# A change to a kernel

A Trainium2 kernel in Tile for eight cores. Each change is traced through the code before it is run; then its result is given, and at the end why.

## The inputs

From the reference program:

~~~python
D_MODEL = 1024
BATCH = 1
SEQ = 256
DEPTH = 2
EXPAND = 2
MIX_W = EXPAND * D_MODEL
A_W = MIX_W // 2
B_W = MIX_W - A_W
POOL_WINDOWS = (2, 4, 8, 16)
POOL_GROUPS = len(POOL_WINDOWS)
POOL_CH = A_W // POOL_GROUPS
CONV_K = 31
IN0_W = A_W + 2 * B_W + MIX_W
HEAD_DIM = 64
N_HEADS = D_MODEL // HEAD_DIM
ATT_W = N_HEADS * HEAD_DIM
IN1_W = 4 * ATT_W
MOBA_BLOCK = 256
MOBA_TOPK = 3
Q_CHUNK = 32
N_EVEN = (DEPTH + 1) // 2
N_ODD = DEPTH // 2
EPS = 1e-6
kernel_name = "hybrid_pool_conformer_moba_block"
_drawn_inputs = setup_float32
def setup_float32(seed: int = 0) -> dict:
    key = jax.random.key(0)
    ks = jax.random.split(key, 20)
    f32 = jnp.float32
    nrm = lambda k, shape, scale: jax.random.normal(k, shape, f32) * scale
    return {
        "x": nrm(ks[0], (BATCH, SEQ, D_MODEL), 1.0),
        "norm0_g": 1.0 + nrm(ks[1], (N_EVEN, D_MODEL), 0.05),
        "w_in0": nrm(ks[2], (N_EVEN, D_MODEL, IN0_W), D_MODEL ** -0.5),
        "pool_w": nrm(ks[3], (N_EVEN, POOL_GROUPS, POOL_CH, POOL_CH), POOL_CH ** -0.5),
        "pool_scale": 1.0 + nrm(ks[4], (N_EVEN, A_W), 0.1),
        "conv_w": nrm(ks[5], (N_EVEN, CONV_K, B_W), CONV_K ** -0.5),
        "conv_b": nrm(ks[6], (N_EVEN, B_W), 0.02),
        "cnorm_g": 1.0 + nrm(ks[7], (N_EVEN, B_W), 0.05),
        "cnorm_b": nrm(ks[8], (N_EVEN, B_W), 0.02),
        "w_out0": nrm(ks[9], (N_EVEN, MIX_W, D_MODEL), 0.5 * MIX_W ** -0.5),
        "norm1_g": 1.0 + nrm(ks[10], (N_ODD, D_MODEL), 0.05),
        "w_in1": nrm(ks[11], (N_ODD, D_MODEL, IN1_W), D_MODEL ** -0.5),
        "q_norm_g": 1.0 + nrm(ks[12], (N_ODD, HEAD_DIM), 0.05),
        "k_norm_g": 1.0 + nrm(ks[13], (N_ODD, HEAD_DIM), 0.05),
        "w_out1": nrm(ks[14], (N_ODD, ATT_W, D_MODEL), 0.5 * ATT_W ** -0.5),
    }
def setup_float32(seed=0):
    import zlib
    import numpy as np
    out = dict(_drawn_inputs(seed))
    spreads = {}
    factors = {'norm0_g': 3.293,
     'pool_scale': 3.115,
     'conv_b': 8.0,
     'cnorm_g': 7.703,
     'cnorm_b': 8.0,
     'norm1_g': 6.1,
     'q_norm_g': 8.0,
     'k_norm_g': 8.0}
    for name, (base, spread) in spreads.items():
        noise = np.random.default_rng([zlib.crc32(name.encode()), seed]).standard_normal(out[name].shape)
        drawn = base * np.exp(spread * noise) if base else spread * noise
        out[name] = __import__('jax').numpy.asarray(drawn.astype(out[name].dtype))
    for name, factor in factors.items():
        out[name] = (out[name] * factor).astype(out[name].dtype)
    return out
def setup_inputs():
    return {k: jnp.asarray(v).astype(jnp.bfloat16) for k, v in setup_float32(0).items()}
~~~

## The kernel

This version passes the check below.

~~~python
import numpy as np
import ml_dtypes
from concourse import mybir
import concourse.bass as bass
F16 = mybir.dt.float16
BF = mybir.dt.bfloat16
F32 = mybir.dt.float32
ALU = mybir.AluOpType
ACT = mybir.ActivationFunctionType
AX = mybir.AxisListType
CORES = ("core_a", "core_b", "hbm")
EPS = 1e-6
SC = 16.0
NEG = -1e30
def input_shard_spec():
    return {
        "pool_w": (None, ("core_a", "core_b"), None, "hbm"),
        "pool_scale": (None, CORES),
        "conv_w": (None, None, CORES),
        "conv_b": (None, CORES),
        "cnorm_g": (None, CORES),
        "cnorm_b": (None, CORES),
        "w_out0": (None, None, CORES),
        "norm1_g": (None, CORES),
        "w_out1": (None, None, CORES),
    }
def _constants():
    bf = ml_dtypes.bfloat16
    pool = np.zeros((4, 256, 256), np.float32)
    for g, w in enumerate((2, 4, 8, 16)):
        for t in range(256):
            lo = max(t + 1 - w, 0)
            pool[g, lo:t + 1, t] += 1.0 / (t + 1 - lo)
            pool[g, t, t] -= 1.0
    slopes = np.exp2(-8.0 * np.arange(1, 17, dtype=np.float32) / 16).astype(np.float32)
    ab = slopes[:, None] * np.arange(256, dtype=np.float32)[None, :]
    hi = ab.astype(bf)
    mid = (ab - hi.astype(np.float32)).astype(bf)
    lo_ = (ab - hi.astype(np.float32) - mid.astype(np.float32)).astype(bf)
    row = np.stack([hi, mid, lo_], 0).reshape(3, 8, 512).transpose(1, 0, 2).copy()
    return pool.astype(np.float16), row
def kernel(tc, ins, outs):
    nc = tc.nc
    out = outs[0]
    pool_np, row_np = _constants()
    pm_d = nc.inline_tensor(pool_np, name="cst_pm")
    row_d = nc.inline_tensor(row_np, name="cst_row")
    V, A, P, G, S = nc.vector, nc.scalar, nc.tensor, nc.gpsimd, nc.sync
    with tc.sbuf_pool(name="sb", bufs=1) as sb, tc.psum_pool(name="ps", bufs=7) as pp, \
            tc.psum_pool(name="pw", bufs=1) as pwp:
        def T(shape, dt, name):
            return sb.tile(shape, dt, name=name)
        def PS(shape, dt=F32):
            return pp.tile(shape, dt, name="psum", tag="psum")
        stall = T([128, 8, 4], F32, "stall")
        s1all = T([128, 8, 2], F32, "s1all")
        ya_all = [T([128, 8, 128], F16, f"ya_all{n}") for n in range(2)]
        yb_all = [T([128, 8, 128], F16, f"yb_all{n}") for n in range(2)]
        h1 = [T([128, 8, 128], F16, f"h1_{n}") for n in range(2)]
        y1all = [T([128, 8, 128], F16, f"y1all{n}") for n in range(2)]
        oall = [T([64, 8, 128], BF, f"oall{n}") for n in range(4)]
        bufs = [stall, s1all] + ya_all + yb_all + h1 + y1all + oall
        with tc.collective(replica_groups=[list(range(8))], shared_outs=[b[:] for b in bufs], sems=len(bufs)) as cc, \
                tc.manual_schedule():
            sems = list(cc.sems)
            def gather(dst, src, spread=False):
                r = sems.pop()
                if spread:
                    inc = cc.remote_dma_broadcast_einops(dst[:], src, remote_sem=r, repeat="R (a k) f -> S (R a) k f", sizes={"k": 8})
                else:
                    inc = cc.remote_dma_broadcast_einops(dst[:], src, remote_sem=r, repeat="R p f -> S p R f")
                cc.wait_inc(r, inc, acquire=[dst[:]])
            hs = [slice(0, 128), slice(128, 256)]
            c1 = [slice(0, 1), slice(1, 2)]
            xt = T([128, 2, 1024], BF, "xt")
            xr = ins["x"][0].rearrange("(n p) d -> p n d", p=128)
            S.dma_start(out=xt[:, :, 0:512], in_=xr[:, :, 0:512])
            pid = S.partition_id()
            rows_a = T([8, 128], BF, "rows_a")
            A.dma_start(out=rows_a[:], in_=ins["norm0_g"][0].rearrange("(k p) -> k p", p=128))
            A.dma_start(out=xt[:, :, 512:1024], in_=xr[:, :, 512:1024])
            rows_b = T([31, 128], BF, "rows_b")
            A.dma_start(out=rows_b[:], in_=ins["conv_w"][0])
            A.preload_act_table_set("silu_and_others")
            wrm = T([128, 256], BF, "wrm")
            V.memset(wrm[:], 0.0)
            pdum = pwp.tile([128, 256], F32, name="pdum")
            def warm(n):
                for _ in range(n):
                    P.matmul(pdum[:], lhsT=wrm[:, 0:128], rhs=wrm[:], start=True, stop=True, skip_group_check=True)
            idf = T([128, 128], F32, "idf")
            G.memset(idf[:], 1.0)
            G.affine_select(out=idf[:], in_=idf[:], pattern=[[-1, 128]], compare_op=ALU.is_equal, fill=0.0, base=0, channel_multiplier=1)
            idb = T([128, 128], BF, "idb")
            V.tensor_copy(idb[:], idf[:])
            zi = T([128, 164], F16, "zi")
            V.memset(zi[:], 0.0)
            idh = zi[:, 30:158]
            V.tensor_copy(idh, idf[:])
            id4 = T([128, 32], BF, "id4")
            for q in range(4):
                sl = slice(q * 32, q * 32 + 32)
                V.tensor_copy(id4[sl, :], idf[sl, sl])
            nhalf = T([128, 2], F32, "nhalf")
            V.memset(nhalf[:], -0.5)
            onesf = T([128, 1], F32, "onesf")
            V.memset(onesf[:], 1.0)
            ones3 = T([128, 128], BF, "ones3")
            V.memset(ones3[:], 1.0)
            onesh = T([128, 128], F16, "onesh")
            V.memset(onesh[:], 1.0)
            win = ins["w_in0"][0].rearrange("(k p) (c n) -> p k c n", p=128, c=5)
            wb = T([128, 8, 2, 128], BF, "wb")
            for lo in (0, 4):
                for c in (1, 0):
                    S.dma_start(out=wb[:, lo:lo + 4, c], in_=win[:, lo:lo + 4, 1 + c, bass.ds(pid * 128, 128)])
            wa = T([128, 8, 256], BF, "wa")
            for lo in (0, 4):
                S.dma_start(out=wa[:, lo:lo + 4], in_=win[:, lo:lo + 4, 0, bass.ds((pid // 2) * 256, 256)])
            wz = T([128, 2, 8, 128], BF, "wz")
            pw = T([128, 2, 128], BF, "pw")
            pm = T([128, 2, 256], F16, "pm")
            for j in range(2):
                for lo in (0, 4):
                    S.dma_start(out=wz[:, j, lo:lo + 4], in_=win[:, lo:lo + 4, 3 + j, bass.ds(pid * 128, 128)])
                if j == 0:
                    S.dma_start(out=pw[:], in_=ins["pool_w"][0, 0].rearrange("(p j) e -> p j e", j=2))
                    S.dma_start(out=pm[:], in_=pm_d[bass.ds(pid // 2, 1)].rearrange("o (j p) t -> p (o j) t", p=128))
            wo0 = T([128, 2, 8, 128], BF, "wo0")
            win1 = ins["w_in1"][0].rearrange("(k p) (c n) -> p k c n", p=128, c=4)
            w1 = T([128, 4, 8, 128], BF, "w1")
            wo1 = T([128, 8, 128], BF, "wo1")
            alr = T([128, 512], BF, "alr")
            G.memset(alr[:], 0.0)
            def load_wo0(j):
                S.dma_start(out=wo0[:, j], in_=ins["w_out0"][0, j * 1024:(j + 1) * 1024].rearrange("(p k) d -> p k d", k=8))
            def load_w1(c, lo, n=4, gate=True):
                if gate:
                    V.memset(w1[0:1, c, lo, 0:1], 0.0)
                S.dma_start(out=w1[:, c, lo:lo + n], in_=win1[:, lo:lo + n, c, bass.ds(pid * 128, 128)])
            load_wo0(1)
            S.dma_start(out=alr[0:3, :], in_=row_d[bass.ds(pid, 1)].rearrange("o r k -> r (o k)"))
            load_w1(0, 0, 4, False)
            rows_d = T([1, 128], BF, "rows_d")
            G.dma_start(out=rows_d[:], in_=ins["conv_b"][:, :])
            rows_c = T([6, 128], BF, "rows_c")
            for j, nm_ in enumerate(["cnorm_g", "cnorm_b", "pool_scale", "norm1_g"]):
                G.dma_start(out=rows_c[j:j + 1, :], in_=ins[nm_][:, :])
            for j, nm_ in enumerate(["q_norm_g", "k_norm_g"]):
                G.dma_start(out=rows_c[4 + j:5 + j, :].rearrange("o (h d) -> o h d", h=2), in_=ins[nm_][:, :].unsqueeze(1).to_broadcast([1, 2, 64]))
            warm(11)
            pss = PS([128, 8], BF)
            P.transpose(pss[:], rows_a[:], idb[0:8, 0:8])
            g0 = T([128, 8], F32, "g0")
            V.tensor_scalar(out=g0[:], in0=pss[:], scalar1=1.0 / SC, scalar2=None, op0=ALU.mult)
            ssq = T([128, 2, 2], F32, "ssq")
            junk = T([128, 4, 512], BF, "junk")
            hT = T([128, 8, 256], F16, "hT")
            pst = []
            psw = None
            def evict(k):
                V.tensor_scalar(out=hT[:, k], in0=pst[k // 2][:, k % 2], scalar1=g0[:, k:k + 1], scalar2=None, op0=ALU.mult)
            for d in range(2):
                for k in range(4 * d, 4 * d + 4):
                    if k % 2 == 0:
                        pst.append(PS([128, 2, 256], BF))
                    for n in range(2):
                        P.transpose(pst[k // 2][:, k % 2, hs[n]], xt[:, n, k * 128:(k + 1) * 128], idb[:])
                if d == 0:
                    psw = PS([128, 33])
                    for b in range(4):
                        for q in range(4):
                            P.matmul(psw[32 * q:32 * q + 32, 8 * b:8 * b + 8], lhsT=rows_b[:, 32 * b:32 * b + 32], rhs=idb[0:31, q:q + 29:4], start=True, stop=True, skip_group_check=True)
                for n in range(2):
                    A.activation(junk[:, 2 * d + n], xt[:, n, d * 512:(d + 1) * 512], ACT.Square, scale=1.0 / 256, accum_out=ssq[:, d, n:n + 1])
            P.matmul(psw[:, 32:33], lhsT=rows_d[:], rhs=ones3[0:1, 0:1], start=True, stop=True, skip_group_check=True)
            for k in range(6):
                evict(k)
            ms = T([128, 2], F32, "ms")
            V.scalar_tensor_tensor(out=ms[:], in0=ssq[:, 0], scalar=4 * EPS / (SC * SC), in1=ssq[:, 1], op0=ALU.add, op1=ALU.add)
            evict(6)
            evict(7)
            r0h = T([128, 2], F32, "r0h")
            G.tensor_tensor(out=r0h[:], in0=ms[:], in1=nhalf[:], op=ALU.pow)
            pidg = G.partition_id()
            xc = T([128, 2, 128], BF, "xc")
            G.tensor_copy(xc[:], xt[:, :, bass.ds(pidg * 128, 128)])
            mkq = T([128, 4, 128], BF, "mkq")
            G.memset(mkq[:], 0.0)
            G.affine_select(out=mkq[:, 2:4], in_=mkq[:, 2:4], pattern=[[0, 2], [1, 128]], compare_op=ALU.is_ge, fill=NEG, base=0, channel_multiplier=-1)
            mqk = T([128, 2, 2, 128], BF, "mqk")
            G.memset(mqk[:], 0.0)
            G.affine_select(out=mqk[:, :, 1], in_=mqk[:, :, 1], pattern=[[0, 2], [-1, 128]], compare_op=ALU.is_ge, fill=NEG, base=0, channel_multiplier=1)
            w4 = T([128, 8, 4], BF, "w4")
            cbias = T([128, 1], F32, "cbias")
            V.tensor_copy(w4[:].rearrange("p i b -> p b i"), psw[:, 0:32].rearrange("p (b i) -> p b i", b=4))
            V.tensor_copy(cbias[:], psw[:, 32:33])
            dg = T([128, 32, 32], BF, "dg")
            def diag(lo, hi):
                V.tensor_tensor(out=dg[:, lo:hi], in0=id4[:].unsqueeze(1).to_broadcast([128, hi - lo, 32]), in1=w4[:].rearrange("p i b -> p (i b)")[:, lo:hi].unsqueeze(2).to_broadcast([128, hi - lo, 32]), op=ALU.mult)
            pbb = [PS([128, 2, 128]) for n in range(2)]
            for k in range(4):
                for n in range(2):
                    P.matmul(pbb[n][:], lhsT=hT[:, k, hs[n]], rhs=wb[:, k], start=(k == 0), stop=False, skip_group_check=True)
            for c in (1, 0):
                for k in range(4, 8):
                    for n in range(2):
                        P.matmul(pbb[n][:, c], lhsT=hT[:, k, hs[n]], rhs=wb[:, k, c], start=False, stop=(k == 7), skip_group_check=True)
            pu = [PS([128, 284]) for b in range(4)]
            diag(0, 32)
            th = T([128, 2, 128], F32, "th")
            uT = T([128, 2, 128], F16, "uT")
            zir = T([128, 2, 164], F16, "zir")
            for n in range(2):
                A.activation(th[:, n], pbb[n][:, 1], ACT.Tanh, scale=r0h[:, c1[n]])
                V.tensor_scalar(out=zir[:, n], in0=zi[:], scalar1=r0h[:, c1[n]], scalar2=None, op0=ALU.mult)
            for n in range(2):
                V.scalar_tensor_tensor(out=uT[:, n], in0=th[:, n], scalar=1.0, in1=pbb[n][:, 0], op0=ALU.add, op1=ALU.mult)
            psa = []
            def aproj(j, lo, hi):
                if lo == 0:
                    psa.append(PS([128, 256]))
                for k in range(lo, hi):
                    P.matmul(psa[j][:], lhsT=wa[:, k, j::2], rhs=hT[:, k], start=(k == 0), stop=(k == 7))
            aproj(0, 0, 4)
            psr = PS([128, 256])
            for n in range(2):
                P.matmul(psr[:, hs[n]], lhsT=onesh[:], rhs=zir[:, n, 30:158], start=True, stop=True)
            warm(1)
            u4 = T([128, 4, 284], F16, "u4")
            for b in range(4):
                for n in range(2):
                    for q in range(4):
                        sl = slice(q, 158) if n == 0 else slice(30, 156 + q)
                        lo = 0 if n == 0 else 158 - q
                        P.matmul(pu[b][32 * q:32 * q + 32, lo:lo + sl.stop - sl.start], lhsT=uT[:, n, 32 * b:32 * b + 32], rhs=zir[:, n, sl], start=True, stop=True, skip_group_check=True)
                if b % 2 == 0:
                    V.tensor_copy(u4[:, b], pu[b][:, 0:284])
                else:
                    A.copy(u4[:, b], pu[b][:, 0:284])
            aproj(0, 4, 8)
            a16 = T([128, 2, 256], F16, "a16")
            A.copy(a16[:, 0], psa[0][:])
            rb = T([128, 256], F32, "rb")
            A.activation(rb[:], psr[:], ACT.Copy, scale=2.0)
            pc = [PS([128, 128]) for n in range(2)]
            for n in range(2):
                for i in range(8):
                    for b in range(4):
                        P.matmul(pc[n][32 * b:32 * b + 32, :], lhsT=dg[:, 4 * i + b], rhs=u4[:, b, 4 * i + n * 128:4 * i + n * 128 + 128], start=(i == 0), stop=(i == 7), skip_group_check=True)
            c16 = T([128, 2, 128], F16, "c16")
            csq = T([128, 2, 128], BF, "csq")
            for n in range(2):
                V.tensor_scalar(out=c16[:, n], in0=pc[n][:], scalar1=cbias[:], scalar2=None, op0=ALU.add)
            A.activation(csq[:, 0], c16[:, 0], ACT.Square)
            V.tensor_tensor(out=csq[:, 1], in0=c16[:, 1], in1=c16[:, 1], op=ALU.mult)
            idb16 = T([128, 128], BF, "idb16")
            V.tensor_scalar(out=idb16[:], in0=idf[:], scalar1=1.0 / SC, scalar2=None, op0=ALU.mult)
            z = T([128, 2, 256], F32, "z")
            sz = T([128, 2, 256], F32, "sz")
            tot = T([128, 2, 2], F32, "tot")
            qv = T([128, 3, 2], F32, "qv")
            vv = T([128, 2], F32, "vv")
            mean = T([128, 2], F32, "mean")
            rs = T([128, 2], F32, "rs")
            ln = T([128, 2, 128], F16, "ln")
            yb = T([128, 2, 128], F32, "yb")
            y = T([128, 2, 256], F16, "y")
            b16 = T([128, 2, 128], F16, "b16")
            psz = {}
            def zproj(j, lo, hi):
                if lo == 0:
                    psz[j] = PS([128, 256])
                for k in range(lo, hi):
                    P.matmul(psz[j][:], lhsT=wz[:, j, k], rhs=hT[:, k], start=(k == 0), stop=(k == 7))
            def zact(j, cols=slice(0, 256)):
                V.tensor_tensor(out=z[:, j, cols], in0=psz[j][:, cols], in1=rb[:, cols], op=ALU.mult)
                A.activation(sz[:, j, cols], z[:, j, cols], ACT.Silu)
            st = T([128, 4], F32, "st")
            pst4 = PS([128, 4])
            def stat(n):
                P.matmul(pst4[:, n:n + 1], lhsT=c16[:, n], rhs=onesh[:, 0:1], start=True, stop=True, skip_group_check=True)
            def statq(n):
                P.matmul(pst4[:, 2 + n:3 + n], lhsT=csq[:, n], rhs=ones3[:, 0:1], start=True, stop=True, skip_group_check=True)
            aproj(1, 0, 4)
            stat(0)
            statq(0)
            stat(1)
            aproj(1, 4, 5)
            statq(1)
            V.tensor_copy(st[:], pst4[:])
            gather(stall, st[:])
            V.memset(wo0[0:1, 0, 0, 0:1], 0.0)
            load_wo0(0)
            load_w1(0, 4)
            load_w1(1, 0)
            load_w1(1, 4, 2)
            aproj(1, 5, 8)
            psv = PS([128, 6], BF)
            P.transpose(psv[:], rows_c[:], idb[0:6, 0:6])
            vec = T([128, 6], F32, "vec")
            V.tensor_copy(vec[:], psv[:])
            cng, cnb, psc, g1, qkg = (T([128, 1], F32, nm) for nm in ("cng", "cnb", "psc", "g1", "qkg"))
            V.tensor_scalar(out=cng[:], in0=vec[:, 0:1], scalar1=32.0, scalar2=None, op0=ALU.mult)
            V.tensor_copy(cnb[:], vec[:, 1:2])
            V.tensor_scalar(out=psc[:], in0=vec[:, 2:3], scalar1=2.0 / SC, scalar2=None, op0=ALU.mult)
            V.tensor_copy(g1[:], vec[:, 3:4])
            V.scalar_tensor_tensor(out=qkg[:], in0=vec[:, 4:5], scalar=0.125, in1=vec[:, 5:6], op0=ALU.mult, op1=ALU.mult)
            A.copy(a16[:, 1], psa[1][:])
            zproj(0, 0, 4)
            psb = [PS([128, 128]) for n in range(2)]
            for n in range(2):
                for j in range(2):
                    P.matmul(psb[n][:], lhsT=a16[:, j, hs[n]], rhs=pw[:, j], start=(j == 0), stop=(j == 1))
                A.activation(b16[:, n], psb[n][:], ACT.Copy, scale=r0h[:, c1[n]])
            zproj(0, 4, 8)
            V.tensor_reduce(out=tot[:].rearrange("p a b -> p (a b)"), in_=stall[:].rearrange("p r f -> p f r"), axis=AX.X, op=ALU.add)
            V.scalar_tensor_tensor(out=qv[:, 0], in0=tot[:, 0], scalar=-1.0 / 1024, in1=tot[:, 0], op0=ALU.mult, op1=ALU.mult)
            V.tensor_scalar(out=qv[:, 1], in0=tot[:, 1], scalar1=-1.0, scalar2=None, op0=ALU.mult)
            V.tensor_scalar(out=qv[:, 2], in0=tot[:, 1], scalar1=1024 * EPS, scalar2=None, op0=ALU.add)
            for n in range(2):
                V.tensor_scalar(out=vv[:, c1[n]], in0=qv[:, 0, c1[n]], scalar1=qv[:, 1, c1[n]], scalar2=qv[:, 2, c1[n]], op0=ALU.max, op1=ALU.add)
            G.tensor_tensor(out=rs[:], in0=vv[:], in1=nhalf[:], op=ALU.pow)
            V.tensor_scalar(out=mean[:], in0=tot[:, 0], scalar1=1.0 / 1024, scalar2=None, op0=ALU.mult)
            pcT = PS([128, 2, 128], F16)
            for n in range(2):
                P.transpose(pcT[:, n], c16[:, n], idh)
            zact(0)
            zproj(1, 0, 3)
            psy = PS([128, 256])
            for n in range(2):
                P.matmul(psy[:], lhsT=b16[:, n], rhs=pm[:, n], start=(n == 0), stop=(n == 1))
            zproj(1, 3, 6)
            def yaout(n):
                V.scalar_tensor_tensor(out=y[:, 0, hs[n]], in0=psy[:, hs[n]], scalar=psc[:], in1=sz[:, 0, hs[n]], op0=ALU.mult, op1=ALU.mult)
                gather(ya_all[n], y[:, 0, hs[n]], True)
            def ybout(n):
                V.scalar_tensor_tensor(out=y[:, 1, hs[n]], in0=yb[:, n], scalar=1.0 / SC, in1=sz[:, 1, hs[n]], op0=ALU.mult, op1=ALU.mult)
                gather(yb_all[n], y[:, 1, hs[n]], True)
            def lnorm(n):
                V.tensor_scalar(out=ln[:, n], in0=pcT[:, n], scalar1=mean[:, c1[n]], scalar2=rs[:, c1[n]], op0=ALU.subtract, op1=ALU.mult)
            def lntr(n):
                P.transpose(ptn[:, n], ln[:, n], idh)
            def lnact(n):
                A.activation(yb[:, n], ptn[:, n], ACT.Silu, scale=cng[:], bias=cnb[:])
            t1 = T([128, 2], F32, "t1")
            et1 = T([128, 2], F32, "et1")
            lt = T([128, 2], F32, "lt")
            r1 = T([128, 2], F32, "r1")
            qsq = T([128, 2, 256], F32, "qsq")
            qm = T([128, 2, 4], F32, "qm")
            qr = T([128, 2, 4], F32, "qr")
            qk16 = T([128, 2, 2, 128], F16, "qk16")
            ex = T([128, 2, 128], F32, "ex")
            zr = T([128, 2, 128], F32, "zr")
            sz1 = T([128, 2, 128], F32, "sz1")
            kT = T([128, 256], F16, "kT")
            nm = T([128, 2, 2], BF, "nm")
            rl = T([128, 2, 2], F32, "rl")
            y1 = T([128, 2, 128], F16, "y1")
            y1T = T([128, 2, 128], F16, "y1T")
            o16 = T([128, 2, 128], BF, "o16")
            pT = [T([128, n + 1, 2, 128], F16, f"pT{n}") for n in range(2)]
            ptt = {}
            pq, pz, pv, pt, pS, pe, po, pf = ({} for _ in range(8))
            def qkproj(n):
                pq[n] = PS([128, 2, 128])
                for k in range(8):
                    P.matmul(pq[n][:], lhsT=h1[n][:, k], rhs=w1[:, 0:2, k], start=(k == 0), stop=(k == 7))
            def proj1(n, d, c):
                if d is pz:
                    d[n] = pdum[:, hs[n]]
                else:
                    d[n] = PS([128, 128])[:]
                for k in range(8):
                    P.matmul(d[n], lhsT=h1[n][:, k], rhs=w1[:, c, k], start=(k == 0), stop=(k == 7), skip_group_check=True)
            def n_sq(n):
                A.activation(qsq[:, n], pq[n][:].rearrange("p a b -> p (a b)"), ACT.Square)
            def n_red(n):
                V.tensor_reduce(out=qm[:, n], in_=qsq[:, n].rearrange("p (a d) -> p a d", d=64), axis=AX.X, op=ALU.add)
            def n_ln(n):
                A.activation(qm[:, n], qm[:, n], ACT.Ln, scale=1.0 / 64, bias=et1[:, c1[n]])
            def n_exp(n):
                A.activation(qr[:, n], qm[:, n], ACT.Exp, scale=-0.5)
            def n_mul(n):
                V.tensor_tensor(
                    out=qk16[:, n].rearrange("p c (h d) -> p (c h) d", d=64),
                    in0=pq[n][:].rearrange("p c (h d) -> p (c h) d", d=64),
                    in1=qr[:, n].unsqueeze(2).to_broadcast([128, 4, 64]), op=ALU.mult)
            def qktr_pe(n):
                if n == 0:
                    ptt[1] = PS([128, 2, 128], F16)
                ptt[0, n] = PS([128, 128], F16)
                P.transpose(ptt[1][:, n], qk16[:, n, 1], idh)
                P.transpose(ptt[0, n][:], qk16[:, n, 0], idh)
            def qktr_kev(n):
                A.copy(kT[:, hs[n]], ptt[1][:, n])
            def qktr_qev(n):
                for h in range(2):
                    sl = slice(h * 64, h * 64 + 64)
                    V.tensor_scalar(out=qT[sl, n, h], in0=ptt[0, n][sl, :], scalar1=qkg[sl], scalar2=None, op0=ALU.mult)
            def s_pre(n):
                w = 128 * (n + 1)
                pS[n] = PS([128, 2, w])
                P.matmul(pS[n][:], lhsT=idb[:], rhs=mqk[:, :, 1 - n:2].rearrange("p h a b -> p h (a b)"), start=True, stop=False, skip_group_check=True)
                P.matmul(pS[n][:], lhsT=ones3[:], rhs=alr[:].rearrange("r (h k) -> r h k", h=2)[:, :, 0:w], start=False, stop=False, skip_group_check=True)
            def s_mm(n):
                for h in range(2):
                    P.matmul(pS[n][:, h], lhsT=qT[:, n, h], rhs=kT[:, 0:128 * (n + 1)], start=False, stop=(h == 1), skip_group_check=True)
            def s_max(n):
                V.tensor_reduce(out=nm[:, n], in_=pS[n][:], axis=AX.X, op=ALU.max, negate=True)
            def e_pre(n):
                pe[n] = PS([128, n + 1, 2, 128])
                P.matmul(pe[n][:].rearrange("p j h q -> p (j h) q"), lhsT=idb[:], rhs=mkq[:, 2 - 2 * n:4], start=True, stop=False, skip_group_check=True)
                for j in range(n + 1):
                    for h in range(2):
                        P.matmul(pe[n][:, j, h], lhsT=alr[:, h * 256 + j * 128:h * 256 + (j + 1) * 128], rhs=ones3[:], start=False, stop=False, skip_group_check=True)
            def e_mm(n):
                for j in range(n + 1):
                    P.matmul(pe[n][:, j], lhsT=kT[:, hs[j]], rhs=qT[:, n], start=False, stop=False, skip_group_check=True)
            def e_max_pe(n):
                for j in range(n + 1):
                    for h in range(2):
                        P.matmul(pe[n][:, j, h], lhsT=nm[:, n, h:h + 1].to_broadcast([128, 128]), rhs=idb[:], start=False, stop=True, skip_group_check=True)
            def e_exp(n):
                A.activation(pT[n][:], pe[n][:], ACT.Exp)
            def vcopy(n):
                V.tensor_scalar(out=v16[:, n, :, 0:64], in0=pv[n].rearrange("p (h d) -> p h d", d=64), scalar1=r1[:, c1[n]], scalar2=None, op0=ALU.mult)
            def zrelu(n):
                A.activation(zr[:, n], pz[n], ACT.Relu, scale=r1[:, c1[n]], bias=c40[:, 0:1])
            def zsig1():
                A.activation(ex[:], zr[:], ACT.Exp, scale=-1.0, bias=c40[:, 0:1])
                G.tensor_scalar(out=zr[:], in0=zr[:], scalar1=-40.0, scalar2=None, op0=ALU.add)
            def zsig2():
                A.activation(ex[:], ex[:], ACT.Ln, bias=1.0)
            def zsig3():
                A.activation(ex[:], ex[:], ACT.Exp, scale=-1.0, bias=c40[:, 1:2])
            def zmul(n):
                G.tensor_tensor(out=sz1[:, n], in0=zr[:, n], in1=ex[:, n], op=ALU.mult)
            def pvmm(n):
                po[n] = PS([128, 2, 65])
                for h in range(2):
                    for j in range(n + 1):
                        P.matmul(po[n][:, h], lhsT=pT[n][:, j, h], rhs=v16[:, j, h], start=(j == 0), stop=(j == n))
            def y1out(n):
                V.reciprocal(rl[:, n].unsqueeze(2), po[n][:, :, 64:65])
                for h in range(2):
                    V.scalar_tensor_tensor(out=y1[:, n, h * 64:(h + 1) * 64], in0=po[n][:, h, 0:64], scalar=rl[:, n, h:h + 1], in1=sz1[:, n, h * 64:(h + 1) * 64], op0=ALU.mult, op1=ALU.mult)
            def y1send(n):
                py = PS([128, 128], F16)
                P.transpose(py[:], y1[:, n], idh)
                if n == 0:
                    A.copy(y1T[:, n], py[:])
                else:
                    V.tensor_copy(y1T[:, n], py[:])
                gather(y1all[n], y1T[:, n], True)
            def out_pre(n):
                pf[n] = PS([128, 128])
                P.matmul(pf[n][:], lhsT=x1[:, hs[n]], rhs=idf[:], start=True, stop=False)
            def outproj(n):
                for k in range(8):
                    P.matmul(pf[n][:], lhsT=y1all[n][:, k], rhs=wo1[:, k], start=False, stop=(k == 7))
                V.tensor_scalar(out=o16[:, n], in0=pf[n][:], scalar1=SC, scalar2=None, op0=ALU.mult)
                for a in range(2):
                    gather(oall[2 * n + a], o16[a * 64:a * 64 + 64, n])
                for a in range(2):
                    q = 2 * n + a
                    (S, A)[a].dma_start(out=out[0, q * 64:q * 64 + 64, :], in_=oall[q][:].rearrange("p r c -> p (r c)"))
            x1 = T([128, 256], F32, "x1")
            x1sq = T([128, 256], BF, "x1sq")
            h1c = T([128, 256], F16, "h1c")
            s1 = T([128, 2], F32, "s1")
            ptn = PS([128, 2, 128], F16)
            lnorm(0)
            lntr(0)
            zproj(1, 6, 8)
            lnact(0)
            yaout(0)
            s_pre(1)
            e_pre(1)
            ps1 = [PS([128, 128])]
            P.matmul(ps1[0][:], lhsT=xc[:, 0], rhs=idb16[:], start=True, stop=False, skip_group_check=True)
            zact(1, hs[0])
            lnorm(1)
            lntr(1)
            ybout(0)
            lnact(1)
            zact(1, hs[1])
            yaout(1)
            ybout(1)
            load_w1(1, 6, 2)
            ps1.append(PS([128, 128]))
            P.matmul(ps1[1][:], lhsT=xc[:, 1], rhs=idb16[:], start=True, stop=False, skip_group_check=True)
            A.preload_act_table_set("natural_log_exp_and_others")
            v16 = T([128, 2, 2, 65], F16, "v16")
            V.memset(v16[:, :, :, 64:65], 1.0)
            qT = T([128, 2, 2, 128], F16, "qT")
            V.memset(qT[:], 0.0)
            c40 = T([128, 2], F32, "c40")
            V.memset(c40[:, 0:1], 40.0)
            V.memset(c40[:, 1:2], -float(np.log(SC)))
            for n in range(2):
                p = ps1[n]
                for k in range(8):
                    P.matmul(p[:], lhsT=wo0[:, 0, k], rhs=ya_all[n][:, k], start=False, stop=False, skip_group_check=True)
                if n == 0:
                    warm(2)
                for k in range(8):
                    P.matmul(p[:], lhsT=wo0[:, 1, k], rhs=yb_all[n][:, k], start=False, stop=(k == 7), skip_group_check=True)
                A.activation(h1c[:, hs[n]], p[:], ACT.Copy, scale=g1[:])
                gather(h1[n], h1c[:, hs[n]])
                V.tensor_copy(x1[:, hs[n]], p[:])
                V.tensor_tensor(out=x1sq[:, hs[n]], in0=x1[:, hs[n]], in1=x1[:, hs[n]], op=ALU.mult)
                if n == 0:
                    load_w1(3, 0)
            s_pre(0)
            warm(2)
            ps2 = PS([128, 2])
            for n in range(2):
                P.matmul(ps2[:, c1[n]], lhsT=x1sq[:, hs[n]], rhs=ones3[:, 0:1], start=True, stop=True)
            V.tensor_copy(s1[:], ps2[:])
            gather(s1all, s1[:])
            load_w1(3, 4)
            load_w1(2, 0)
            load_w1(2, 4)
            V.memset(wo1[0:1, 0, 0:1], 0.0)
            S.dma_start(out=wo1[:], in_=ins["w_out1"][0].rearrange("(p k) d -> p k d", k=8))
            V.tensor_reduce(out=t1[:], in_=s1all[:].rearrange("p r f -> p f r"), axis=AX.X, op=ALU.add)
            V.tensor_scalar(out=et1[:], in0=t1[:], scalar1=EPS / 1024, scalar2=EPS * EPS / (SC * SC), op0=ALU.mult, op1=ALU.add)
            V.tensor_scalar(out=t1[:], in0=t1[:], scalar1=1.0 / 1024, scalar2=EPS / (SC * SC), op0=ALU.mult, op1=ALU.add)
            qkproj(0)
            n_sq(0)
            n_red(0)
            qkproj(1)
            A.activation(lt[:], t1[:], ACT.Ln)
            n_ln(0)
            n_sq(1)
            n_exp(0)
            n_red(1)
            n_mul(0)
            n_ln(1)
            n_exp(1)
            A.activation(r1[:], lt[:], ACT.Exp, scale=-0.5)
            proj1(0, pz, 3)
            proj1(1, pz, 3)
            qktr_pe(0)
            qktr_kev(0)
            n_mul(1)
            zrelu(0)
            qktr_qev(0)
            e_pre(0)
            qktr_pe(1)
            qktr_kev(1)
            zrelu(1)
            qktr_qev(1)
            zsig1()
            proj1(0, pv, 2)
            s_mm(0)
            e_mm(0)
            s_max(0)
            zsig2()
            s_mm(1)
            e_mm(1)
            s_max(1)
            e_max_pe(0)
            proj1(1, pv, 2)
            e_exp(0)
            zsig3()
            zmul(0)
            zmul(1)
            e_max_pe(1)
            e_exp(1)
            vcopy(0)
            vcopy(1)
            pvmm(0)
            y1out(0)
            out_pre(0)
            pvmm(1)
            y1send(0)
            y1out(1)
            out_pre(1)
            y1send(1)
            warm(7)
            outproj(0)
            warm(1)
            outproj(1)
~~~

## The check

Each version is built for the chip and then run in the instruction-level simulator with its race detector on. The run must end, and the outputs must be finite and agree with the reference within bounds. A version can fail by a data race, a semaphore race, a deadlock, NaN or inf, wrong values, a read of memory that it has not written, or a refusal by the build. The simulator fills memory that was never written with NaN and refuses most reads of bytes that still belong to an earlier tile. Tile gives a tile its slot at its first write; tiles of one tag take their slots in the order in which the code first writes them, while other ready work may be reordered; a deadlock over slots is found when the kernel is built. The race detector takes semaphore waits and drains, with what follows from them, as order. Queue order serves between TensorE's matmuls and transposes, except in the row-tile case below; on another engine it does not order a compute instruction's write after an earlier compute instruction's read, whatever the distance. It also counts as data races, when nothing orders them, two engines on one PSUM bank and 32-partition quadrant, reads included; two matmuls from different row tiles of one tiling mode into one bank and quadrant; and two Pool instructions in which different Q7 cores both read or both write the same 16 partitions, the cores being counted from each operand's start partition. A wait on an engine's compute instruction covers its earlier compute instructions. Most reads of SBUF or PSUM bytes last written under another tensor's name are refused, padding included.

## Change 1, to the kernel above

~~~diff
--- before.py
+++ after.py
@@ -58,7 +58,7 @@
         yb_all = [T([128, 8, 128], F16, f"yb_all{n}") for n in range(2)]
         h1 = [T([128, 8, 128], F16, f"h1_{n}") for n in range(2)]
         y1all = [T([128, 8, 128], F16, f"y1all{n}") for n in range(2)]
-        oall = [T([64, 8, 128], BF, f"oall{n}") for n in range(4)]
+        oall = [T([128 if n == 0 else 64, 8, 128], BF, f"oall{n}") for n in range(3)]
         bufs = [stall, s1all] + ya_all + yb_all + h1 + y1all + oall
         with tc.collective(replica_groups=[list(range(8))], shared_outs=[b[:] for b in bufs], sems=len(bufs)) as cc, \
                 tc.manual_schedule():
@@ -259,7 +259,7 @@
             z = T([128, 2, 256], F32, "z")
             sz = T([128, 2, 256], F32, "sz")
             tot = T([128, 2, 2], F32, "tot")
-            qv = T([128, 3, 2], F32, "qv")
+            qv = T([128, 1, 2], F32, "qv")
             vv = T([128, 2], F32, "vv")
             mean = T([128, 2], F32, "mean")
             rs = T([128, 2], F32, "rs")
@@ -303,9 +303,6 @@
             cng, cnb, psc, g1, qkg = (T([128, 1], F32, nm) for nm in ("cng", "cnb", "psc", "g1", "qkg"))
             V.tensor_scalar(out=cng[:], in0=vec[:, 0:1], scalar1=32.0, scalar2=None, op0=ALU.mult)
             V.tensor_copy(cnb[:], vec[:, 1:2])
-            V.tensor_scalar(out=psc[:], in0=vec[:, 2:3], scalar1=2.0 / SC, scalar2=None, op0=ALU.mult)
-            V.tensor_copy(g1[:], vec[:, 3:4])
-            V.scalar_tensor_tensor(out=qkg[:], in0=vec[:, 4:5], scalar=0.125, in1=vec[:, 5:6], op0=ALU.mult, op1=ALU.mult)
             A.copy(a16[:, 1], psa[1][:])
             zproj(0, 0, 4)
             psb = [PS([128, 128]) for n in range(2)]
@@ -316,12 +313,13 @@
             zproj(0, 4, 8)
             V.tensor_reduce(out=tot[:].rearrange("p a b -> p (a b)"), in_=stall[:].rearrange("p r f -> p f r"), axis=AX.X, op=ALU.add)
             V.scalar_tensor_tensor(out=qv[:, 0], in0=tot[:, 0], scalar=-1.0 / 1024, in1=tot[:, 0], op0=ALU.mult, op1=ALU.mult)
-            V.tensor_scalar(out=qv[:, 1], in0=tot[:, 1], scalar1=-1.0, scalar2=None, op0=ALU.mult)
-            V.tensor_scalar(out=qv[:, 2], in0=tot[:, 1], scalar1=1024 * EPS, scalar2=None, op0=ALU.add)
-            for n in range(2):
-                V.tensor_scalar(out=vv[:, c1[n]], in0=qv[:, 0, c1[n]], scalar1=qv[:, 1, c1[n]], scalar2=qv[:, 2, c1[n]], op0=ALU.max, op1=ALU.add)
+            V.tensor_tensor(out=vv[:], in0=qv[:, 0], in1=tot[:, 1], op=ALU.add)
+            V.tensor_scalar(out=vv[:], in0=vv[:], scalar1=0.0, scalar2=1024 * EPS, op0=ALU.max, op1=ALU.add)
             G.tensor_tensor(out=rs[:], in0=vv[:], in1=nhalf[:], op=ALU.pow)
             V.tensor_scalar(out=mean[:], in0=tot[:, 0], scalar1=1.0 / 1024, scalar2=None, op0=ALU.mult)
+            V.tensor_scalar(out=psc[:], in0=vec[:, 2:3], scalar1=2.0 / SC, scalar2=None, op0=ALU.mult)
+            V.tensor_copy(g1[:], vec[:, 3:4])
+            V.scalar_tensor_tensor(out=qkg[:], in0=vec[:, 4:5], scalar=0.125, in1=vec[:, 5:6], op0=ALU.mult, op1=ALU.mult)
             pcT = PS([128, 2, 128], F16)
             for n in range(2):
                 P.transpose(pcT[:, n], c16[:, n], idh)
@@ -362,6 +360,7 @@
             o16 = T([128, 2, 128], BF, "o16")
             pT = [T([128, n + 1, 2, 128], F16, f"pT{n}") for n in range(2)]
             ptt = {}
+            pse0 = []
             pq, pz, pv, pt, pS, pe, po, pf = ({} for _ in range(8))
             def qkproj(n):
                 pq[n] = PS([128, 2, 128])
@@ -401,17 +400,19 @@
                     V.tensor_scalar(out=qT[sl, n, h], in0=ptt[0, n][sl, :], scalar1=qkg[sl], scalar2=None, op0=ALU.mult)
             def s_pre(n):
                 w = 128 * (n + 1)
-                pS[n] = PS([128, 2, w])
-                P.matmul(pS[n][:], lhsT=idb[:], rhs=mqk[:, :, 1 - n:2].rearrange("p h a b -> p h (a b)"), start=True, stop=False, skip_group_check=True)
-                P.matmul(pS[n][:], lhsT=ones3[:], rhs=alr[:].rearrange("r (h k) -> r h k", h=2)[:, :, 0:w], start=False, stop=False, skip_group_check=True)
+                if n == 0:
+                    pse0.append(PS([128, 2, 2, 128]))
+                pS[n] = pse0[0][:, 0] if n == 0 else PS([128, 2, w])[:]
+                P.matmul(pS[n], lhsT=idb[:], rhs=mqk[:, :, 1 - n:2].rearrange("p h a b -> p h (a b)"), start=True, stop=False, skip_group_check=True)
+                P.matmul(pS[n], lhsT=ones3[:], rhs=alr[:].rearrange("r (h k) -> r h k", h=2)[:, :, 0:w], start=False, stop=False, skip_group_check=True)
             def s_mm(n):
                 for h in range(2):
                     P.matmul(pS[n][:, h], lhsT=qT[:, n, h], rhs=kT[:, 0:128 * (n + 1)], start=False, stop=(h == 1), skip_group_check=True)
             def s_max(n):
-                V.tensor_reduce(out=nm[:, n], in_=pS[n][:], axis=AX.X, op=ALU.max, negate=True)
+                V.tensor_reduce(out=nm[:, n], in_=pS[n], axis=AX.X, op=ALU.max, negate=True)
             def e_pre(n):
-                pe[n] = PS([128, n + 1, 2, 128])
-                P.matmul(pe[n][:].rearrange("p j h q -> p (j h) q"), lhsT=idb[:], rhs=mkq[:, 2 - 2 * n:4], start=True, stop=False, skip_group_check=True)
+                pe[n] = pse0[0][:, 1:2] if n == 0 else PS([128, n + 1, 2, 128])[:]
+                P.matmul(pe[n].rearrange("p j h q -> p (j h) q"), lhsT=idb[:], rhs=mkq[:, 2 - 2 * n:4], start=True, stop=False, skip_group_check=True)
                 for j in range(n + 1):
                     for h in range(2):
                         P.matmul(pe[n][:, j, h], lhsT=alr[:, h * 256 + j * 128:h * 256 + (j + 1) * 128], rhs=ones3[:], start=False, stop=False, skip_group_check=True)
@@ -423,7 +424,7 @@
                     for h in range(2):
                         P.matmul(pe[n][:, j, h], lhsT=nm[:, n, h:h + 1].to_broadcast([128, 128]), rhs=idb[:], start=False, stop=True, skip_group_check=True)
             def e_exp(n):
-                A.activation(pT[n][:], pe[n][:], ACT.Exp)
+                A.activation(pT[n][:], pe[n], ACT.Exp)
             def vcopy(n):
                 V.tensor_scalar(out=v16[:, n, :, 0:64], in0=pv[n].rearrange("p (h d) -> p h d", d=64), scalar1=r1[:, c1[n]], scalar2=None, op0=ALU.mult)
             def zrelu(n):
@@ -461,11 +462,14 @@
                 for k in range(8):
                     P.matmul(pf[n][:], lhsT=y1all[n][:, k], rhs=wo1[:, k], start=False, stop=(k == 7))
                 V.tensor_scalar(out=o16[:, n], in0=pf[n][:], scalar1=SC, scalar2=None, op0=ALU.mult)
-                for a in range(2):
-                    gather(oall[2 * n + a], o16[a * 64:a * 64 + 64, n])
-                for a in range(2):
-                    q = 2 * n + a
-                    (S, A)[a].dma_start(out=out[0, q * 64:q * 64 + 64, :], in_=oall[q][:].rearrange("p r c -> p (r c)"))
+                if n == 0:
+                    gather(oall[0], o16[:, 0])
+                    S.dma_start(out=out[0, 0:128, :], in_=oall[0][:].rearrange("p r c -> p (r c)"))
+                else:
+                    for a in range(2):
+                        gather(oall[1 + a], o16[a * 64:a * 64 + 64, 1])
+                    for a in range(2):
+                        (A, S)[a].dma_start(out=out[0, 128 + a * 64:192 + a * 64, :], in_=oall[1 + a][:].rearrange("p r c -> p (r c)"))
             x1 = T([128, 256], F32, "x1")
             x1sq = T([128, 256], BF, "x1sq")
             h1c = T([128, 256], F16, "h1c")
@@ -507,10 +511,9 @@
                     warm(2)
                 for k in range(8):
                     P.matmul(p[:], lhsT=wo0[:, 1, k], rhs=yb_all[n][:, k], start=False, stop=(k == 7), skip_group_check=True)
-                A.activation(h1c[:, hs[n]], p[:], ACT.Copy, scale=g1[:])
+                V.tensor_scalar(out=h1c[:, hs[n]], in0=p[:], scalar1=g1[:], scalar2=None, op0=ALU.mult)
                 gather(h1[n], h1c[:, hs[n]])
-                V.tensor_copy(x1[:, hs[n]], p[:])
-                V.tensor_tensor(out=x1sq[:, hs[n]], in0=x1[:, hs[n]], in1=x1[:, hs[n]], op=ALU.mult)
+                A.activation(x1sq[:, hs[n]], p[:], ACT.Square)
                 if n == 0:
                     load_w1(3, 0)
             s_pre(0)
@@ -525,6 +528,8 @@
             load_w1(2, 4)
             V.memset(wo1[0:1, 0, 0:1], 0.0)
             S.dma_start(out=wo1[:], in_=ins["w_out1"][0].rearrange("(p k) d -> p k d", k=8))
+            for n in range(2):
+                V.tensor_copy(x1[:, hs[n]], ps1[n][:])
             V.tensor_reduce(out=t1[:], in_=s1all[:].rearrange("p r f -> p f r"), axis=AX.X, op=ALU.add)
             V.tensor_scalar(out=et1[:], in0=t1[:], scalar1=EPS / 1024, scalar2=EPS * EPS / (SC * SC), op0=ALU.mult, op1=ALU.add)
             V.tensor_scalar(out=t1[:], in0=t1[:], scalar1=1.0 / 1024, scalar2=EPS / (SC * SC), op0=ALU.mult, op1=ALU.add)
@@ -564,8 +569,8 @@
             s_max(1)
             e_max_pe(0)
             proj1(1, pv, 2)
+            zsig3()
             e_exp(0)
-            zsig3()
             zmul(0)
             zmul(1)
             e_max_pe(1)
~~~

### Trace

**Step 1. Hunks.**
- `oall`: four 64-partition tiles become one of 128 partitions and two of 64. `bufs`, `shared_outs` and `sems` shrink with it.
- `qv`: shape [128,3,2] becomes [128,1,2]. The variance arithmetic now uses `vv` in two instructions.
- `psc`, `g1`, `qkg`: the three writes move below `mean`.
- `pse0`: one [128,2,2,128] F32 PSUM tile carries `pS[0]` in half 0 and `pe[0]` in half 1. `pS` and `pe` now hold access patterns instead of tiles.
- `outproj`: row half 0 uses one gather and one store. Half 1 uses two of each, with queues swapped.
- `h1c` moves to Vector. `x1sq` becomes a Scalar Square read from PSUM. The `x1` copy moves after the `wo1` load.
- `zsig3` is issued before `e_exp(0)`.

**Step 2. Collective semaphores and `oall`.** `bufs` has 2+2+2+2+2+3 = 13 names by groups, namely stall, s1all, ya 2, yb 2, h1 2, y1all 2, oall 3. Gathers popped: stall 1, ya 2, yb 2, h1 2, s1all 1, y1all 2, oall 1+2 = 13. Pops equal semaphores, one each. `gather(oall[0], o16[:, 0])` sends [128,128] into [128,8,128], the same pattern as `gather(h1[n], ...)`. Output rows are 0:128, then 128+64a to 192+64a: 128–192 and 192–256, so all 256 are covered. `oall` shrinks from 8 KiB to 6 KiB per partition. Closed.

**Step 3. Variance.** The old form is max(q0, -t1) + (t1 + c), which equals max(q0 + t1, 0) + c. The new pair, `in0=qv[:, 0], in1=tot[:, 1], op=ALU.add` and then `scalar1=0.0, scalar2=1024 * EPS, op0=ALU.max, op1=ALU.add`, gives that. `qv[:, 0]` is written just before, and slices 1 and 2 have no remaining reader. All operands are SBUF fp32.

**Step 4. Moved vectors.** Is a moved value read early? `psc` is first read in `yaout(0)`, `g1` in the `h1c` write, `qkg` in `qktr_qev(0)`. All three readers are written later than the new lines. `vec` is written before them.

**Step 5. `h1c`, `x1sq`, `x1`.** Vector reads `p` with a per-partition scalar, and Scalar reads the same bank for the Square. The Trainium skill's PSUM page counts two engines reading one bank and quadrant as a collision; both reads name the same tile, so Tile's same-bank tracking within a tensor orders them. The late `V.tensor_copy(x1[:, hs[n]], ps1[n][:])` keeps both `ps1` slots longer. `x1` is first read in `out_pre(0)`, much later.

**Step 6. Slots.** After the loop over n, the live tiles are pS[1], pe[1], ps1[0], ps1[1], pse0 and ps2, six; `pq[0]` makes seven. `pq[1]` needs a release: ps2 is read by `V.tensor_copy(s1[:], ps2[:])`, and ps1 by the x1 copies, both written before `qkproj(0)` and dependent on nothing from `qkproj`. Then pS[1], pe[1], pse0, pq[0], pq[1], ptt[1], ptt[0,0] make seven; ptt[0,1] takes pq[0]'s slot, whose last reader `n_mul(0)` is already written. `pv[0]` follows the same way with pq[1] released by `n_mul(1)`. No cycle appears.

**Step 7. The shared bank `pse0`.** Size: 2·2·128·4 = 2048 bytes, one whole bank. Half 0 is columns 0–255, half 1 columns 256–511, all four quadrants. The issue order on TensorE is:
- `s_pre(0)`: the mask into columns 0–255 with `start=True`, then the alibi with `start=False`. Bits 0–255 are set, and the data are mask + alibi.
- `e_pre(0)`, written after `qktr_qev(0)`: `P.matmul(pe[n].rearrange(...), lhsT=idb[:], rhs=mkq[:, 2 - 2 * n:4], start=True, ...)` into columns 256–511.
- `s_mm(0)`: two matmuls into columns 0–127 and 128–255, `start=False`.

Does the second `start=True` reach half 0? The Trainium skill's PSUM page says a first matmul clears the written-bits of the whole 2 KiB bank over the quadrants it writes, leaving the data, and that a later matmul without the flag overwrites where the bit is clear. So bits 0–255 become clear at `e_pre(0)`. `s_mm(0)` at h=0 then overwrites columns 0–127 and at h=1 columns 128–255. Mask and alibi are lost from `pS[0]`, with no error raised, and `skip_group_check=True` is on each of these.

**Step 8. Does the loss matter, since the maximum only shifts the softmax?** `s_max(0)` writes `nm[:, 0]` = −max over all 128 keys of the bare scores. `e_max_pe(0)` adds it to `pe[0]`, which itself stays intact: its own bits are set after `e_pre(0)`, and `s_mm(0)` clears nothing. Any moderate shift would cancel through `V.reciprocal(rl...)`, so the size decides.

`qkg` is 0.125·gq·gk with both gains drawn near 1 and multiplied by 8, so about 8. Normalised q and k have 64 entries of RMS 1, so a dot product spreads by about 8, and scores by about 64. The unmasked maximum over 128 keys is then about 150.
- Query 0: only key 0 survives `mkq`. Its score is around 0 ± 64, so the exponent is typically below −50. `pT[0]` is F16, whose smallest value is near exp(−17): every entry rounds to 0. Column 64 of `po[0]`, the row sum through `v16[..., 64:65]` = 1, is 0. The reciprocal is inf, and `po` · inf is 0·inf = NaN.
- Late queries, steepest slope 0.707: the alibi adds up to about 0.707·127 ≈ 90 that the maximum omits. An exponent above 11.1 exceeds F16's 65504, giving inf.

With 16 heads and many early queries, at least one such row is practically certain.

**Step 9. Other accesses to that bank.** `s_max(0)` on Vector is preceded by `e_mm(0)` and followed by `e_max_pe(0)`; both are the same tile, and `e_max_pe(0)` also needs `nm`. Tile serialises the engines. `pe[1]` and `pS[1]` keep separate banks and are unaffected. No race arises.

**Step 10. `zsig3` swap.** `zsig3` reads and writes `ex`; `e_exp(0)` touches `pT[0]` and `pe[0]`. They share no bytes, and `zmul` still follows both.

**Step 11. Weighing.** The one fault is the cleared bits in `pse0`, fixed by TensorE order on every schedule. Its first visible effect is a zero row sum or an F16 overflow in query half 0, leading to inf in `rl` or `pT` and NaN in `y1`. Finite wrong values would be the lesser form, but the score spread makes that unlikely. The forecast is NaN or inf.

Verdict before the run: it produces NaN or inf (chance of passing: 3 in 100).

### Result

The version produced NaN or inf.

~~~text
concourse.bass_interp.WorkerFailure: Worker process crashed during simulation: 1 (exit code 1), 2 (exit code 1), 3 (exit code 1), 4 (exit code 1), 5 (exit code 1), 6 (exit code 1), 7 (exit code 1), 8 (exit code 1)
Worker 1 raised bass_rust.NonfiniteError: the PE array's copy of I-785's weights has 150 nonfinite elements, 0.91552734375%
(The other workers' errors are in this exception's `raised`, and on stderr.)
~~~

## Trying a fix

Steps 7 and 8 found it. The message's 150 nonfinite elements are 0.9155% of a 128×128 weight load, likely F16 infinities in `pT[0][:, 0, h]` loaded by `pvmm(0)`; I-785's source line is not shown. `e_pre(0)` must set the mask without clearing the bank's bits.

~~~diff
--- before.py
+++ after.py
@@ -413,5 +413,5 @@
             def e_pre(n):
                 pe[n] = pse0[0][:, 1:2] if n == 0 else PS([128, n + 1, 2, 128])[:]
-                P.matmul(pe[n].rearrange("p j h q -> p (j h) q"), lhsT=idb[:], rhs=mkq[:, 2 - 2 * n:4], start=True, stop=False, skip_group_check=True)
+                P.matmul(pe[n].rearrange("p j h q -> p (j h) q"), lhsT=idb[:], rhs=mkq[:, 2 - 2 * n:4], start=(n == 1), stop=False, skip_group_check=True)
                 for j in range(n + 1):
                     for h in range(2):
~~~

The first matmul of `s_pre(0)` clears all 512 columns' bits and sets only 0–255, so the unflagged mask of `e_pre(0)` overwrites columns 256–511 and leaves the mask and alibi of `pS[0]` to accumulate. `pe[1]` keeps its own flag. No slot or byte is added. The remaining risk is a check that takes the unflagged first write as a read of the slot's older bytes, or a fault hidden behind this one. Chance of passing: 87 in 100.

The patched version passed the check.

The passing run confirms that clearing the flag on `e_pre(0)`'s mask is enough, with no fault behind it; which operand held the 150 elements it does not show. The patched version was not run on a chip. The patch cures the fault and adds no order: the shared bank stays, and nothing is given up. Issuing the flagged mask of `e_pre(0)` before an unflagged `s_pre(0)` would also do. No run tested the other hunks alone.

## Why change 1 failed

The Trainium skill's PSUM page gives the rule: a matmul with the first flag clears the written-bits of the whole 2 KiB bank in the quadrants it writes, and a later one without it overwrites where a bit is clear. Before the change, `pS[0]` and `pe[0]` were separate `PS` tiles, so separate banks.

On a chip the harm is real: the same page, measured on trn2, gives wrong sums with no error, and the inf follows from the arithmetic (not run).

The trace in hindsight. Step 7 decided it, and step 8 carried the lost alibi to the F16 overflow. The deciding steps 7 and 8 hold. The recount agrees: 13 sends against 13 semaphores, 2·2·128·4 = 2048 bytes, 0.707·127 ≈ 90, `qkg` about 0.125·8·8 = 8.

Step 8 offered two routes, a zero row sum and an overflow. The message points to the overflow on worker 1: it names weights, and `pT[0][:, 0, h]` is the weights operand of `pvmm(0)`, which comes before the reciprocal. The message numbers the workers from 1 to 8; if worker 1 is core 0, its heads in `row_d` have slopes 0.707 and 0.5, up to about 90 and 64 at key 127. On that reading the zero-sum route was not reached in that worker.

That the build gave a program bears out step 6 on the slots, and the patched version passed with every other hunk of the change in place.

To carry over. When two accumulation groups share a PSUM bank and a 32-partition quadrant, list every `start=True` that writes there in issue order, and check that none falls between another group's first write and its later accumulating matmuls. A group begun without the flag needs, at its first write, the bits of its columns clear or the data there zero; the `start=True` of `s_pre(0)` leaves the bits clear for `e_pre(0)`.
